# A change to a kernel

A Trainium2 kernel in Tile. Each change is traced through the code before it is run; then its result is given, and at the end why.

## The inputs

From the reference program:

~~~python
D_MODEL = 1024
BATCH = 1
SEQ = 1024
DEPTH = 2
N_MIXERS = 2
N_META = 16
POOL_WINDOWS = (2, 4, 8, 16)
N_POOL_GROUPS = len(POOL_WINDOWS)
POOL_GC = D_MODEL // N_POOL_GROUPS
HEAD_DIM = 64
N_HEADS = D_MODEL // (2 * HEAD_DIM)
V_DIM = 2 * HEAD_DIM
Q_BLOCK = 128
N_BUCKETS = 32
MAX_DISTANCE = 128
D_FF = ((8 * D_MODEL + 3 * 256 - 1) // (3 * 256)) * 256
N_POOL_LAYERS = (DEPTH + 1) // 2
N_ATTN_LAYERS = DEPTH // 2
RMS_EPS = 1e-6
NEG_INF = -1e30
kernel_name = "hybrid_pool_diffattn_swiglu"
_drawn_inputs = setup_inputs
def setup_inputs(seed: int = 0) -> dict:
    key = jax.random.key(seed)
    ks = jax.random.split(key, 20)
    f32 = jnp.float32
    nrm = lambda k, s, sc: jax.random.normal(k, s, f32) * sc
    D, F = D_MODEL, D_FF
    return {
        "x": nrm(ks[0], (BATCH, SEQ, D), 1.0),
        "meta_tokens": nrm(ks[1], (N_META, D), 1.0),
        "rel_bias": nrm(ks[2], (N_BUCKETS, N_HEADS), 0.5),
        "mix_norm_g": 1.0 + nrm(ks[3], (DEPTH, D), 0.05),
        "ffn_norm_g": 1.0 + nrm(ks[4], (DEPTH, D), 0.05),
        "pool_w": nrm(ks[5], (N_POOL_LAYERS, N_POOL_GROUPS, POOL_GC, POOL_GC), POOL_GC ** -0.5),
        "pool_scale": 1.0 + nrm(ks[6], (N_POOL_LAYERS, D), 0.1),
        "attn_w_qkv": nrm(ks[7], (N_ATTN_LAYERS, D, 3 * D), D ** -0.5),
        "attn_w_o": nrm(ks[8], (N_ATTN_LAYERS, D, D), D ** -0.5),
        "lambda_q1": nrm(ks[9], (N_ATTN_LAYERS, HEAD_DIM), 0.1),
        "lambda_k1": nrm(ks[10], (N_ATTN_LAYERS, HEAD_DIM), 0.1),
        "lambda_q2": nrm(ks[11], (N_ATTN_LAYERS, HEAD_DIM), 0.1),
        "lambda_k2": nrm(ks[12], (N_ATTN_LAYERS, HEAD_DIM), 0.1),
        "subln_g": 1.0 + nrm(ks[13], (N_ATTN_LAYERS, V_DIM), 0.05),
        "ffn_w_gate": nrm(ks[14], (DEPTH, D, F), D ** -0.5),
        "ffn_w_up": nrm(ks[15], (DEPTH, D, F), D ** -0.5),
        "ffn_w_down": nrm(ks[16], (DEPTH, F, D), F ** -0.5),
        "final_norm_g": 1.0 + nrm(ks[17], (D,), 0.05),
    }
def setup_inputs(seed=0):
    import zlib
    import numpy as np
    out = dict(_drawn_inputs(seed))
    spreads = {}
    factors = {}
    for name, (base, spread) in spreads.items():
        noise = np.random.default_rng([zlib.crc32(name.encode()), seed]).standard_normal(out[name].shape)
        drawn = base * np.exp(spread * noise) if base else spread * noise
        out[name] = __import__('jax').numpy.asarray(drawn.astype(out[name].dtype))
    for name, factor in factors.items():
        out[name] = (out[name] * factor).astype(out[name].dtype)
    return out
~~~

## The kernel

This version passes the check below. Parts that the changes do not touch are left out, as marked.

~~~python
import math
from contextlib import ExitStack
import numpy as np
import concourse.bass as bass
import concourse.tile as tile
from concourse import mybir
F32 = mybir.dt.float32
F32R = mybir.dt.float32r
AF = mybir.ActivationFunctionType
ALU = mybir.AluOpType
AX = mybir.AxisListType
P = 128
D = 1024
KT = D // P
N_META = 16
SEQ = 1024
L = SEQ + N_META
F = 2816
FT = F // P
NH = 8
HD = 64
WC = (348, 348, 344)
C0 = (0, 348, 696)
NCH = 3
WMAX = 348
HALO = 16
KB = 116
NKB = 9
NBUCK = 32
MAXDIST = 128
EPS = 1e-6
NEG = -1e30
LAMBDA_INIT = 0.8 - 0.6 * math.exp(-0.3 * 1)
BW = 240
NU = BW + P - 1
# ... lines 36 to 41 stand in the diff
        nc = self.nc
        self.const = ctx.enter_context(tc.tile_pool(name="const", bufs=1))
        self.xnp = ctx.enter_context(tc.tile_pool(name="xnp", bufs=6))
        self.wp = ctx.enter_context(tc.tile_pool(name="wp", bufs=4))
        self.psA = ctx.enter_context(tc.tile_pool(name="psA", bufs=2, space=bass.MemoryType.PSUM))
        self.psB = ctx.enter_context(tc.tile_pool(name="psB", bufs=4, space=bass.MemoryType.PSUM))
        c = self.const
        self.ident = c.tile([P, P], F32, name="ident")
        self.ones = c.tile([P, P], F32, name="ones")
        self.vec = c.tile([P, 49], F32, name="vec")
        self.eps = c.tile([P, 1], F32, name="eps")
        self.flip = c.tile([P, P], F32, name="flip")
# ... lines 54 to 59 stand in the diff
    def psb(self, nm):
# ... lines 61 to 67 stand in the diff
        nc.sync.dma_start(raw, src)
# ... lines 69 to 75 stand in the diff
        wh, wl = w
        xh, xl = x
# ... lines 78 to 124 stand in the diff
    def open_ffn_pools(self, ctx):
        tc = self.tc
        self.hp = ctx.enter_context(tc.tile_pool(name="hp", bufs=1, reuse_waits="tile"))
        self.dp = ctx.enter_context(tc.tile_pool(name="dp", bufs=4, reuse_waits="tile"))
        self.fp = ctx.enter_context(tc.tile_pool(name="fp", bufs=7, reuse_waits="tile"))
        self.tp = ctx.enter_context(tc.tile_pool(name="tp", bufs=2, reuse_waits="tile"))
    def mix_gen(self, c, mx, pw, r):
        nc = self.nc
        w = WC[c]
        h = self.hs[c]
        hr = self.xnp.tile([P, KT, WMAX + HALO], F32, tag="xx", name=f"hr_{c}")
# ... lines 136 to 140 left out
        src = {}
        def window(g):
            win = 2 << g
            eng = nc.gpsimd if g == 3 else nc.vector
# ... lines 145 to 166 left out
        for g in range(4):
# ... lines 168 to 175 left out
            for kk in range(2):
                k = 2 * g + kk
                t = x[:, kk, HALO : HALO + w]
                ph = self.fp.tile([P, WMAX], F32R, tag="ah", name=f"ph_{c}_{k}")
                pl = self.fp.tile([P, WMAX], F32R, tag="al", name=f"pl_{c}_{k}")
                nc.scalar.copy(ph[:, :w], t)
                eng = nc.gpsimd if kk and g < 3 else nc.vector
                eng.tensor_tensor(pl[:, :w], t, ph[:, :w].bitcast(F32), op=ALU.subtract)
                pp.append((ph[:, :w], pl[:, :w]))
            yield
            wv = [t.rearrange("p (g k n) -> p g k n", g=2, k=2) for t in pw[g // 2]]
            for mm in range(2):
                m = 2 * g + mm
                ps = self.psb(f"pm_{c}_{m}")
                for kk in range(2):
                    ww = [t[:, g % 2, kk, mm * P : mm * P + P] for t in wv]
# ... lines 192 to 198 stand in the diff
        def phase_a(f, c, g, u):
            a, b = rng[c]
            w = b - a
            xh, xl = xn[c]
            ps = self.psa(f"gu_{l}_{f}_{c}")
            for s, wt in ((0, g), (1, u)):
                for k in range(KT):
                    ww = [t[:, k * P : k * P + P] for t in wt]
# ... lines 207 to 215 stand in the diff
            nc.scalar.copy(ah[:, :w], at[:, :w])
            nc.vector.tensor_tensor(al[:, :w], at[:, :w], ah[:, :w].bitcast(F32), op=ALU.subtract)
            acts[f, c] = (ah[:, :w], al[:, :w])
        def phase_b(j, fs, c):
            a, b = rng[c]
            w = b - a
            h = self.hs[c]
            for m in range(KT):
                ps = self.psb(f"y_{l}_{j}_{c}_{m}")
                for i, f in enumerate(fs):
                    ww = [t[:, m * P : m * P + P] for t in down[f]]
                    self.mm3(ps[:, :w], ww, acts[f, c], i == 0, i == len(fs) - 1)
                nc.vector.tensor_tensor(h[:, m, a:b], h[:, m, a:b], ps[:, :w], op=ALU.add)
                yield
        def load_gu(f, eng=None):
            return (
                self.load_w(ap["gate"][l * FT + f], self.wp, f"g{l}_{f}", "w", eng),
                self.load_w(ap["up"][l * FT + f], self.wp, f"u{l}_{f}", "w", eng),
# ... lines 234 to 279 stand in the diff
        self.vdram = tc.dram_tile((NH, NU + 1), F32, name="vdram")
        self.lam = c.tile([P, 1], F32, name="lam")
        self.subg = c.tile([P, 1], F32, name="subg")
        with tc.tile_pool(name="su", bufs=1) as su:
            rb = su.tile([NBUCK + 1, NH], F32, name="rb")
            oh = su.tile([NBUCK + 1, NU + 1], F32, name="oh")
# ... lines 286 to 288 left out
            ps = self.psb("ps_bias")
            nc.tensor.matmul(ps[:NH, : NU + 1], rb, oh, start=True, stop=True)
            vs = su.tile([NH, NU + 1], F32, name="vs")
            nc.vector.tensor_copy(vs, ps[:NH, : NU + 1])
# ... lines 293 to 296 left out
            pr = su.tile([P, 2, HD], F32, name="pr")
# ... lines 298 to 303 left out
            nc.vector.scalar_tensor_tensor(self.lam, ex[:, 0:1], LAMBDA_INIT, ex[:, 1:2], op0=ALU.add, op1=ALU.subtract)
            nc.vector.tensor_scalar(self.subg, self.gcol("subg", 0), 1.0 - LAMBDA_INIT, None, op0=ALU.mult)
    def load_bias(self, h):
        raw = self.ap_pool.tile([P, BW], F32, tag="vt", bufs=2, name=f"braw_{h}")
        base = self.vdram[h : h + 1, :BW]
        src = bass.AP(tensor=base.tensor, offset=base.offset, ap=[[1, P], [1, BW]])
        self.nc.sync.dma_start(raw, src)
        ps = self.psb(f"bflip_{h}")
        self.nc.tensor.matmul(ps[:, :BW], self.flip, raw, start=True, stop=True)
        t = self.ap_pool.tile([P, BW], F32, tag="bias", name=f"bias_{h}")
        self.nc.scalar.copy(t, ps[:, :BW])
# ... lines 315 to 331 stand in the diff
        wt = s["w"][wi]
        if c == 1 and wi < 2:
            self.proj_w(h, s, wi + 1)
        a = N_META if (wi == 0 and c == 0) else 0
        b = WC[c]
        xh, xl = xn[c]
        ps = self.psb(f"pj_{h}_{wi}_{c}")
# ... lines 339 to 372 stand in the diff
        w = nk // nseg
        if nseg == 1:
            t = self.psa(f"s_{h}_{i}")
# ... lines 376 to 391 stand in the diff
        ssum = self.sp.tile([P, 2], F32, tag="ssum", name=f"ssum_{h}_{i}")
        E = []
        rs = self.sp.tile([P, 2], F32, tag="rs", name=f"rs_{h}_{i}")
        E = [None, None]
        for m in (1, 0):
            tail = main[m][:, nseg - 1, w - bw : w]
            nc.vector.tensor_tensor(tail, tail, bias, op=ALU.add)
            nm = negm[:, m : m + 1]
            nc.vector.tensor_reduce(nm, main[m], op=ALU.max, axis=AX.XY, negate=True)
            if k0:
                nm2 = self.sp.tile([P, 2], F32, tag="nm2", name=f"nm2_{h}_{m}")
# ... lines 403 to 409 stand in the diff
            if k0:
                s2 = self.sp.tile([P, 1], F32, tag="s2", name=f"s2_{h}_{m}")
                nc.scalar.activation(e[:, :k0], ovf[m], AF.Exp, bias=nm, accum_out=s2)
                nc.vector.tensor_tensor(sm, sm, s2, op=ALU.add)
            nc.vector.reciprocal(rs[:, m : m + 1], sm)
            if m:
                nc.vector.tensor_tensor(rs[:, 1:2], rs[:, 1:2], self.lam, op=ALU.mult)
                nc.gpsimd.tensor_scalar(e[:, :n], e[:, :n], rs[:, 1:2], 1.0, op0=ALU.mult, op1=ALU.mult)
            E[m] = e
        nc.vector.scalar_tensor_tensor(E[0][:, :n], E[0][:, :n], rs[:, 0:1], E[1][:, :n], op0=ALU.mult, op1=ALU.subtract)
        nb = -(-n // KB)
        end = min(nb * KB, L)
        if end > n:
            nc.gpsimd.memset(E[0][:, n:end], 0.0)
        return E[0]
    def flip_a(self, h, i, a):
# ... lines 426 to 433 stand in the diff
            for j, (kb, rows) in enumerate(grp):
                nc.tensor.transpose(pt[:rows, j, :], a[:, kb * KB : kb * KB + rows], self.ident)
            rows = grp[0][1]
            assert all(r == rows for _, r in grp)
            hv = ah[:rows, b0 : b0 + len(grp), :]
            nc.scalar.copy(hv, pt[:rows, : len(grp), :])
            nc.vector.tensor_tensor(al[:rows, b0 : b0 + len(grp), :], pt[:rows, : len(grp), :], hv.bitcast(F32), op=ALU.subtract)
        return ah, al
    def attend(self, h, s, i, aa, o8, ssq):
        nc = self.nc
# ... lines 444 to 462 stand in the diff
        nc.scalar.activation(sq, o8[:, i, :], AF.Square, accum_out=ssq[:, i : i + 1])
    def finish_head(self, h, o8, ssq):
        nc = self.nc
        st = self.sp.tile([P, 8], F32, tag="ost", name=f"ost_{h}")
        nc.scalar.activation(st, ssq, AF.Sqrt, bias=self.eps, scale=1.0 / (2 * HD))
        r8 = self.sp.tile([P, 8], F32, tag="r8", name=f"r8_{h}")
        nc.vector.reciprocal(r8, st)
        nc.gpsimd.tensor_tensor(o8, o8, r8.unsqueeze(2).to_broadcast([P, 8, P]), op=ALU.mult)
        return o8
    def store_head(self, h, o8, ox, rng):
        nc = self.nc
        if ox is None:
            oh = self.ap_pool.tile([P, SEQ], F32R, tag="oh", bufs=1, name=f"oh_{h}")
            ol = self.ap_pool.tile([P, SEQ], F32R, tag="ol", bufs=1, name=f"ol_{h}")
        for j in range(2):
            pt = self.psb(f"ot_{h}_{j}")
            for t in range(4):
                nc.tensor.transpose(pt[:, t * P : t * P + P], o8[:, 4 * j + t, :], self.ident)
            lo, hi = 512 * j, 512 * j + 512
            if ox is None:
                pieces = [(lo, hi, oh[:, lo:hi], ol[:, lo:hi])]
            else:
                pieces = []
                for c in range(NCH):
                    a, b = rng[c]
                    o = C0[c] + a - N_META
                    p0, p1 = max(lo, o), min(hi, o + b - a)
                    if p0 < p1:
                        pieces.append((p0, p1, *[t[:, NH - 1, a + p0 - o : a + p1 - o] for t in ox[c]]))
            for p0, p1, hv, lv in pieces:
                src = pt[:, p0 - lo : p1 - lo]
                nc.scalar.activation(hv, src, AF.Copy, scale=self.subg)
                nc.vector.scalar_tensor_tensor(lv, src, self.subg, hv.bitcast(F32), op0=ALU.mult, op1=ALU.subtract)
        if ox is None:
            nc.sync.dma_start(self.odram[h, 0], oh.bitcast(F32))
            nc.sync.dma_start(self.odram[h, 1], ol.bitcast(F32))
    def load_ox(self, c, rng):
        nc = self.nc
        a, b = rng[c]
        o = C0[c] + a - N_META
        pair = []
        for hl in range(2):
            t = self.xnp.tile([P, KT, WMAX + HALO], F32R, tag="xx", name=f"ox_{c}_{hl}")
            for h0, h1 in ((0, 6), (6, 7)):
# ... lines 507 to 601 stand in the diff
        tail = [(N_META, WC[0]), (0, WC[1]), (0, WC[2])]
        self.hdram = hdram = tc.dram_tile((NCH, P, KT, WMAX), F32, name="hdram")
        with ExitStack() as fctx:
            self.open_ffn_pools(fctx)
            self.hs = self.new_h("0")
            def load_x(c):
                src = ap["x"][:, KT * C0[c] : KT * (C0[c] + WC[c])].rearrange("p (k n) -> p k n", k=KT)
                for k0 in (0, 4):
                    nc.sync.dma_start(self.hs[c][:, k0 : k0 + 4, : WC[c]], src[:, k0 : k0 + 4, :])
            self.cnt = self.const.tile([P, 4, HALO], F32, name="cnt")
# ... lines 612 to 662 stand in the diff
    large = max_exact + (np.log(nf / np.float32(max_exact)) / np.float32(math.log(MAXDIST / max_exact)) * np.float32(NBUCK - max_exact)).astype(np.int32)
    large = np.minimum(large, NBUCK - 1)
    return np.where(n < max_exact, n, large)
def constants():
    onehot = np.zeros((NBUCK + 1, NU + 1), np.float32)
    delta = (NU - 1 - np.arange(NU)) - (P - 1)
    for x, d in enumerate(delta):
# ... lines 670 to 687 left out
def kernel(**inputs):
# ... lines 689 to 694 left out
    xt = np.concatenate([v["meta_tokens"], v["x"][0]], axis=0).T.reshape(KT, P, L).transpose(1, 0, 2)
    xt = np.concatenate([xt[:, :, C0[c] : C0[c] + WC[c]].reshape(P, -1) for c in range(NCH)], axis=1)
# ... lines 697 to 727 left out
~~~

## The check

Each version is built for the chip and then run in the instruction-level simulator with its race detector on. The run must end, and the outputs must be finite and agree with the reference within bounds. A version can fail by a data race, a semaphore race, a deadlock, NaN or inf, wrong values, a read of memory that it has not written, or a refusal by the build. The simulator fills memory that was never written with NaN and refuses most reads of bytes that still belong to an earlier tile. Tile gives a tile its slot at its first write; tiles of one tag take their slots in the order in which the code first writes them, while other ready work may be reordered; a deadlock over slots is found when the kernel is built. The race detector takes semaphore waits and drains, with what follows from them, as order. Queue order serves between TensorE's matmuls and transposes, except in the row-tile case below; on another engine it does not order a compute instruction's write after an earlier compute instruction's read, whatever the distance. It also counts as data races, when nothing orders them, two engines on one PSUM bank and 32-partition quadrant, reads included; two matmuls from different row tiles of one tiling mode into one bank and quadrant; and two Pool instructions in which different Q7 cores both read or both write the same 16 partitions, the cores being counted from each operand's start partition. A wait on an engine's compute instruction covers its earlier compute instructions. Most reads of SBUF or PSUM bytes last written under another tensor's name are refused, padding included.

## Change 1, to the kernel above

~~~diff
--- before.py
+++ after.py
@@ -36,6 +36,18 @@
 VCOLS = {"mix0": 0, "ffn0": 8, "mix1": 16, "ffn1": 24, "fin": 32, "pscale": 40, "subg": 48}
 def kblocks(n):
     return [(b, min(KB, L - b * KB)) for b in range(-(-n // KB))]
+def drain(*gens):
+    gens = list(gens)
+    while gens:
+        for g in list(gens):
+            if next(g, gens) is gens:
+                gens.remove(g)
+def fill(gen, n):
+    for _ in range(n):
+        next(gen, None)
+def seq(*gens):
+    for g in gens:
+        yield from g
 class Trunk:
     def __init__(self, ctx, tc, ap):
         self.ctx, self.tc, self.nc, self.ap = ctx, tc, tc.nc, ap
@@ -54,6 +66,7 @@
         nc.vector.memset(self.ones, 1.0)
         nc.vector.memset(self.eps, EPS)
         self.hs = None
+        self.pre = {0: {"w": {}}}
     def gcol(self, nm, k):
         o = VCOLS[nm] + k
         return self.vec[:, o : o + 1]
@@ -61,7 +74,7 @@
         return self.psB.tile([P, 512], F32, tag="b", name=nm)
     def psa(self, nm):
         return self.psA.tile([P, 2, 512], F32, tag="a", name=nm)
-    def load_w(self, src, pool, nm, tag, eng=None):
+    def load_w(self, src, pool, nm, tag, eng=None, pieces=1):
         nc = self.nc
         eng = eng or nc.vector
         raw = self.wp.tile([P, D], F32, tag="raw", bufs=2, name=f"raw_{nm}")
@@ -69,7 +82,9 @@
         wh = pool.tile([P, D], F32R, tag=f"{tag}h", name=f"{nm}_h")
         wl = pool.tile([P, D], F32R, tag=f"{tag}l", name=f"{nm}_l")
         nc.scalar.copy(wh, raw)
-        eng.tensor_tensor(wl, raw, wh.bitcast(F32), op=ALU.subtract)
+        step = D // pieces
+        for o in range(0, D, step):
+            eng.tensor_tensor(wl[:, o : o + step], raw[:, o : o + step], wh[:, o : o + step].bitcast(F32), op=ALU.subtract)
         return wh, wl
     def mm3(self, out, w, x, first, last):
         nc = self.nc
@@ -78,47 +93,62 @@
         nc.tensor.matmul(out, wh, xh, start=first, stop=False)
         nc.tensor.matmul(out, wh, xl, start=False, stop=False)
         nc.tensor.matmul(out, wl, xh, start=False, stop=last)
-    def rstd(self, h, a, b, nm, npe=2):
+    def rstd_gen(self, out, h, a, b, nm, lag=9):
         nc = self.nc
         w = b - a
-        ps = self.psb(f"ms_{nm}")
-        acc = self.tp.tile([P, WMAX], F32, tag="acc", name=f"acc_{nm}")
-        nacc = KT - npe
+        acc = self.tp.tile([P, WMAX], F32, tag="acc", bufs=3, name=f"acc_{nm}")
         for k in range(KT):
             sq = self.tp.tile([P, WMAX], F32, tag="sq", bufs=3, name=f"sq_{nm}_{k}")
             nc.scalar.activation(sq[:, :w], h[:, k, a:b], AF.Square)
-            if k >= nacc:
-                nc.tensor.matmul(ps[:, :w], self.ones, sq[:, :w], start=k == 0, stop=k == KT - 1)
-            elif k == 0:
+            if k == 0:
                 prev = sq
             else:
                 x = prev if k == 1 else acc
-                nc.gpsimd.tensor_tensor(acc[:, :w], x[:, :w], sq[:, :w], op=ALU.add)
-                if k == nacc - 1:
-                    nc.tensor.matmul(ps[:, :w], self.ones, acc[:, :w], start=True, stop=npe == 0)
-        nc.scalar.activation(acc[:, :w], ps[:, :w], AF.Sqrt, bias=self.eps, scale=1.0 / D)
-        r = self.tp.tile([P, WMAX], F32, tag="rstd", bufs=3, name=f"rstd_{nm}")
-        nc.vector.reciprocal(r[:, :w], acc[:, :w])
-        return r
-    def norm_gen(self, out, h, c, a, b, g, nm, npe=2, npool=3):
+                eng = nc.gpsimd if lag else nc.vector
+                eng.tensor_tensor(acc[:, :w], x[:, :w], sq[:, :w], op=ALU.add)
+        for _ in range(lag):
+            yield
+        ps = self.psb(f"ms_{nm}")
+        blk = [(j, min(KB, w - j)) for j in range(0, w, KB)]
+        ncol = len(blk)
+        rows = min(n for _, n in blk)
+        st = self.tp.tile([P, 2, 4], F32, tag="st", bufs=2, name=f"st_{nm}")
+        for j, (o, n) in enumerate(blk):
+            nc.tensor.matmul(ps[:n, j : j + 1], acc[:, o : o + n], self.ones[:, 0:1], start=True, stop=True)
+        parts = [(0, ncol, KB)] if rows == KB else [(0, ncol - 1, KB), (ncol - 1, ncol, rows)]
+        for c0, c1, n in parts:
+            nc.scalar.activation(st[:n, 0, c0:c1], ps[:n, c0:c1], AF.Sqrt, bias=self.eps[:n], scale=1.0 / D)
+            nc.vector.reciprocal(st[:n, 1, c0:c1], st[:n, 0, c0:c1])
+        yield
+        pr = self.psb(f"mr_{nm}")
+        for j, (o, n) in enumerate(blk):
+            nc.tensor.matmul(pr[:, o : o + n], st[:n, 1, j : j + 1].to_broadcast([n, P]), self.ident[:n, :n], start=True, stop=True)
+        nc.scalar.copy(acc[:, :w], pr[:, :w])
+        out[nm] = acc
+    def rstd(self, h, a, b, nm, lag=0):
+        out = {}
+        drain(self.rstd_gen(out, h, a, b, nm, lag))
+        return out[nm]
+    def norm_gen(self, out, h, c, a, b, g, nm, lag=9, npool=3):
         nc = self.nc
         w = b - a
-        r = self.rstd(h, a, b, nm, npe)
+        o = {}
+        yield from self.rstd_gen(o, h, a, b, nm, lag)
+        r = o[nm]
         yield
         xh = self.xnp.tile([P, KT, WMAX + HALO], F32R, tag="xx", name=f"xh_{nm}")
         xl = self.xnp.tile([P, KT, WMAX + HALO], F32R, tag="xx", name=f"xl_{nm}")
         for k in range(KT):
-            t = self.tp.tile([P, WMAX], F32, tag="sq", bufs=3, name=f"xt_{nm}_{k}")
+            t = self.tp.tile([P, WMAX], F32, tag="xt", bufs=3, name=f"xt_{nm}_{k}")
             nc.vector.scalar_tensor_tensor(t[:, :w], h[:, k, a:b], self.gcol(g, k), r[:, :w], op0=ALU.mult, op1=ALU.mult)
             nc.scalar.copy(xh[:, k, a:b], t[:, :w])
             eng = nc.gpsimd if (k % 2 == 1 and k // 2 < npool) else nc.vector
             eng.tensor_tensor(xl[:, k, a:b], t[:, :w], xh[:, k, a:b].bitcast(F32), op=ALU.subtract)
             yield
         out[c] = (xh, xl)
-    def norm_split(self, h, c, a, b, g, nm, npe=2, npool=3):
+    def norm_split(self, h, c, a, b, g, nm, lag=9, npool=3):
         out = {}
-        for _ in self.norm_gen(out, h, c, a, b, g, nm, npe, npool):
-            pass
+        drain(self.norm_gen(out, h, c, a, b, g, nm, lag, npool))
         return out[c]
     def new_h(self, nm):
         return [self.hp.tile([P, KT, WMAX], F32, tag=f"h{c}", name=f"h{c}_{nm}") for c in range(NCH)]
@@ -192,7 +222,7 @@
                     self.mm3(ps[:, :w], ww, pp[kk], kk == 0, kk == 1)
                 nc.vector.scalar_tensor_tensor(h[:, m, :w], ps[:, :w], self.gcol("pscale", m), h[:, m, :w], op0=ALU.mult, op1=ALU.add)
             yield
-    def ffn(self, l, xn, rng, done, head=None, hook=None, nf=2):
+    def ffn(self, l, xn, rng, done, head=None, hook=None, tailhook=None, nf=2):
         nc, ap = self.nc, self.ap
         chunks = [list(range(i, min(i + nf, FT))) for i in range(0, FT, nf)]
         acts, down = {}, {}
@@ -207,9 +237,9 @@
                     self.mm3(ps[:, s, :w], ww, (xh[:, k, a:b], xl[:, k, a:b]), k == 0, k == KT - 1)
                     if k % 2:
                         yield
-            st = self.tp.tile([P, WMAX], F32, tag="silu", name=f"s_{l}_{f}_{c}")
+            st = self.tp.tile([P, WMAX], F32, tag="silu", bufs=3, name=f"s_{l}_{f}_{c}")
             nc.scalar.activation(st[:, :w], ps[:, 0, :w], AF.Silu)
-            at = self.tp.tile([P, WMAX], F32, tag="act", name=f"a_{l}_{f}_{c}")
+            at = st
             nc.vector.tensor_tensor(at[:, :w], ps[:, 1, :w], st[:, :w], op=ALU.mult)
             ah = self.fp.tile([P, WMAX], F32R, tag="ah", name=f"ah_{l}_{f}_{c}")
             al = self.fp.tile([P, WMAX], F32R, tag="al", name=f"al_{l}_{f}_{c}")
@@ -234,46 +264,37 @@
             )
         def load_d(f, eng=None):
             down[f] = self.load_w(ap["down"][l * FT + f], self.dp, f"d{l}_{f}", "d", eng)
-        def run(*gens):
-            gens = list(gens)
-            while gens:
-                for g in list(gens):
-                    if next(g, self) is self:
-                        gens.remove(g)
-        def seq(*gens):
-            for g in gens:
-                yield from g
         for j, fs in enumerate(chunks):
             first, last = j == 0, j == len(chunks) - 1
             if first or last:
-                eng = nc.gpsimd if first else None
+                eng = None
                 ws = {f: load_gu(f, eng) for f in fs}
                 for f in fs:
                     load_d(f, eng)
             if first:
                 for c in range(NCH):
                     main = seq(*[phase_a(f, c, *ws[f]) for f in fs], phase_b(j, fs, c))
-                    run(main, *([head(c + 1)] if head and c + 1 < NCH else []))
+                    drain(main, *([head(c + 1)] if head and c + 1 < NCH else []))
                 if hook:
                     hook()
             elif last:
-                for c in range(NCH):
-                    run(*[seq(*[phase_a(f, c, *ws[f]) for f in fs])])
-                    if c == 1:
-                        run(phase_b(j, fs, 0))
-                        done(0)
-                        run(phase_b(j, fs, 1))
-                        done(1)
-                run(phase_b(j, fs, NCH - 1))
-                done(NCH - 1)
+                aa = [seq(*[phase_a(f, c, *ws[f]) for f in fs]) for c in range(NCH)]
+                bb = [phase_b(j, fs, c) for c in range(NCH)]
+                drain(seq(aa[0], aa[1], bb[0]))
+                drain(bb[1], done(0))
+                drain(aa[2], done(1))
+                if tailhook:
+                    tailhook()
+                drain(bb[2])
+                drain(done(2))
             else:
                 for f in fs:
                     ws = load_gu(f)
                     load_d(f)
                     for c in range(NCH):
-                        run(phase_a(f, c, *ws))
+                        drain(phase_a(f, c, *ws))
                 for c in range(NCH):
-                    run(phase_b(j, fs, c))
+                    drain(phase_b(j, fs, c))
     def setup_bias(self):
         nc, ap, tc = self.nc, self.ap, self.tc
         c = self.const
@@ -315,17 +336,16 @@
         return t
     def attn_prep(self, h):
         s = self.pre.pop(h, {"w": {}})
-        s["bias"] = self.load_bias(h)
         pl = self.ap_pool
-        s["qh"] = pl.tile([P, L], F32R, tag="qh", name=f"qh_{h}")
-        s["ql"] = pl.tile([P, L], F32R, tag="ql", name=f"ql_{h}")
-        s["kh"] = pl.tile([P, L], F32R, tag="kh", name=f"kh_{h}")
+        for m in range(2):
+            s["qs", m] = pl.tile([P, SEQ], F32R, tag=f"qs{m}", name=f"qs{m}_{h}")
+            s["kd", m] = pl.tile([P, L], F32R, tag=f"kd{m}", name=f"kd{m}_{h}")
         s["kl"] = pl.tile([P, L], F32R, tag="kl", name=f"kl_{h}")
         s["vhl"] = pl.tile([KB, NKB, 2 * P], F32R, tag="vhl", name=f"vhl_{h}")
         return s
     def proj_w(self, h, s, wi):
         if wi not in s["w"]:
-            s["w"][wi] = self.load_w(self.ap["wqkv"][wi * NH + h], self.wp, f"w{wi}_{h}", "w")
+            s["w"][wi] = self.load_w(self.ap["wqkv"][wi * NH + h], self.wp, f"w{wi}_{h}", "w", self.nc.gpsimd if h else None, 4)
     def proj_step(self, h, s, xn, step):
         nc, ap = self.nc, self.ap
         wi, c = divmod(step, NCH)
@@ -339,34 +359,60 @@
         for k in range(KT):
             ww = [t[:, k * P : k * P + P] for t in wt]
             self.mm3(ps[:, : b - a], ww, (xh[:, k, a:b], xl[:, k, a:b]), k == 0, k == KT - 1)
+            if k % 2:
+                yield
         o, w = C0[c] + a, b - a
+        half = [slice(HD * m, HD * m + HD) for m in range(2)]
         if wi == 0:
-            qh, ql = s["qh"][:, o : o + w], s["ql"][:, o : o + w]
-            nc.scalar.activation(qh, ps[:, :w], AF.Copy, scale=HD ** -0.5)
-            nc.vector.scalar_tensor_tensor(ql, ps[:, :w], HD ** -0.5, qh.bitcast(F32), op0=ALU.mult, op1=ALU.subtract)
+            o -= N_META
+            sc = HD ** -0.5
+            for m in range(2):
+                own, oth = half[m], half[1 - m]
+                q = s["qs", m]
+                nc.scalar.activation(q[own, o : o + w], ps[own, :w], AF.Copy, scale=sc)
+                nc.vector.scalar_tensor_tensor(q[oth, o : o + w], ps[own, :w], sc, q[own, o : o + w].bitcast(F32), op0=ALU.mult, op1=ALU.subtract)
         elif wi == 1:
-            kh, kl = s["kh"][:, o : o + w], s["kl"][:, o : o + w]
-            nc.scalar.copy(kh, ps[:, :w])
-            nc.vector.tensor_tensor(kl, ps[:, :w], kh.bitcast(F32), op=ALU.subtract)
+            for m in range(2):
+                own, oth = half[m], half[1 - m]
+                k = s["kd", m]
+                nc.scalar.copy(k[own, o : o + w], ps[own, :w])
+                nc.vector.tensor_tensor(s["kl"][own, o : o + w], ps[own, :w], k[own, o : o + w].bitcast(F32), op=ALU.subtract)
+            if c == NCH - 1:
+                for m in range(2):
+                    own, oth = half[m], half[1 - m]
+                    k = s["kd", m].bitcast(F32)
+                    nc.sync.dma_start(k[oth, :], k[own, :])
         else:
             vt = self.ap_pool.tile([P, WMAX], F32, tag="vt", bufs=2, name=f"vt_{h}_{c}")
             nc.scalar.copy(vt[:, :w], ps[:, :w])
-            pt = self.psb(f"vtr_{h}_{c}").rearrange("p (b n) -> p b n", n=P)
-            bl = kblocks(L)[3 * c : 3 * c + 3]
-            for i, (kb, rows) in enumerate(bl):
-                nc.tensor.transpose(pt[:rows, i, :], vt[:, i * KB : i * KB + rows], self.ident)
-            full = 3 if c < 2 else 2
-            parts = [(0, full, KB)] + ([(2, 3, L - 8 * KB)] if c == 2 else [])
-            for i0, i1, rows in parts:
-                vh = s["vhl"][:rows, 3 * c + i0 : 3 * c + i1, 0:P]
-                vl = s["vhl"][:rows, 3 * c + i0 : 3 * c + i1, P : 2 * P]
-                nc.scalar.copy(vh, pt[:rows, i0:i1, :])
-                nc.vector.tensor_tensor(vl, pt[:rows, i0:i1, :], vh.bitcast(F32), op=ALU.subtract)
+            s["vt", c] = vt
+    def v_split(self, h, s, c):
+        nc = self.nc
+        vt = s.pop(("vt", c))
+        pt = self.psb(f"vtr_{h}_{c}").rearrange("p (b n) -> p b n", n=P)
+        for i, (kb, rows) in enumerate(kblocks(L)[3 * c : 3 * c + 3]):
+            nc.tensor.transpose(pt[:rows, i, :], vt[:, i * KB : i * KB + rows], self.ident)
+        full = 3 if c < 2 else 2
+        parts = [(0, full, KB)] + ([(2, 3, L - 8 * KB)] if c == 2 else [])
+        for i0, i1, rows in parts:
+            vh = s["vhl"][:rows, 3 * c + i0 : 3 * c + i1, 0:P]
+            vl = s["vhl"][:rows, 3 * c + i0 : 3 * c + i1, P : 2 * P]
+            nc.scalar.copy(vh, pt[:rows, i0:i1, :])
+            nc.vector.tensor_tensor(vl, pt[:rows, i0:i1, :], vh.bitcast(F32), op=ALU.subtract)
+    def proj_gen(self, h, s, xn, order):
+        for wi, c in order:
+            drain(self.proj_step(h, s, xn, wi * NCH + c))
+            yield
+        while True:
+            yield
+    def v_pending(self, h, s):
+        for c in range(NCH):
+            if ("vt", c) in s:
+                self.v_split(h, s, c)
     def scores(self, h, s, i):
         nc = self.nc
         pl = self.ap_pool
         n = N_META + P * (i + 1)
-        q0 = N_META + P * i
         nk = n if i < 7 else n - N_META
         k0 = n - nk
         nseg = 1 if nk <= 512 else 2
@@ -376,16 +422,24 @@
             main = [t[:, m : m + 1, :w] for m in range(2)]
         else:
             main = [self.psa(f"s{m}_{h}_{i}")[:, :, :w] for m in range(2)]
-        ovf = [self.psb(f"so{m}_{h}")[:, :N_META] for m in range(2)] if k0 else None
-        def score(outs, ka, kb):
-            for pi, (qq, kk) in enumerate((("qh", "kh"), ("qh", "kl"), ("ql", "kh"))):
-                for m in range(2):
-                    r = slice(HD * m, HD * m + HD)
-                    nc.tensor.matmul(outs[m], s[qq][r, q0 : q0 + P], s[kk][r, ka:kb], start=pi == 0, stop=pi == 2)
+        if k0:
+            so = self.psb(f"so_{h}")
+            ovf = [so[:, 32 * m : 32 * m + N_META] for m in range(2)]
+        qsl = slice(P * i, P * i + P)
+        def score(out, m, ka, kb, low):
+            r = slice(HD * m, HD * m + HD)
+            if low:
+                nc.tensor.matmul(out, s["qs", m][r, qsl], s["kl"][r, ka:kb], start=False, stop=True)
+            else:
+                nc.tensor.matmul(out, s["qs", m][:, qsl], s["kd", m][:, ka:kb], start=True, stop=False)
         for g in range(nseg):
-            score([main[m][:, g, :] for m in range(2)], k0 + g * w, k0 + (g + 1) * w)
+            for low in (False, True):
+                for m in (1, 0):
+                    score(main[m][:, g, :], m, k0 + g * w, k0 + (g + 1) * w, low)
         if k0:
-            score(ovf, 0, N_META)
+            for m in (1, 0):
+                for low in (False, True):
+                    score(ovf[m], m, 0, N_META, low)
         bw = min(BW, n)
         bias = s["bias"][:, BW - bw :]
         negm = self.sp.tile([P, 2], F32, tag="negm", name=f"negm_{h}_{i}")
@@ -403,7 +457,7 @@
                 nc.vector.tensor_reduce(nm2[:, 0:1], ovf[m], op=ALU.max, axis=AX.X, negate=True)
                 nc.vector.tensor_tensor(nm2[:, 1:2], nm2[:, 0:1], nm, op=ALU.min)
                 nm = nm2[:, 1:2]
-            e = pl.tile([P, NKB * KB], F32, tag=f"e{m}", name=f"e{m}_{h}_{i}")
+            e = pl.tile([P, NKB * KB], F32, tag=f"e{m}", bufs=2 - m, name=f"e{m}_{h}_{i}")
             ev = e[:, k0:n].rearrange("p (g w) -> p g w", g=nseg)
             sm = ssum[:, m : m + 1]
             nc.scalar.activation(ev, main[m], AF.Exp, bias=nm, accum_out=sm)
@@ -426,8 +480,8 @@
         nc = self.nc
         n = N_META + P * (i + 1)
         bl = kblocks(n)
-        ah = self.ap_pool.tile([KB, NKB, P], F32R, tag="ath", name=f"ath_{h}_{i}")
-        al = self.ap_pool.tile([KB, NKB, P], F32R, tag="atl", name=f"atl_{h}_{i}")
+        ah = self.ap_pool.tile([KB, NKB, P], F32R, tag="ath", bufs=1, name=f"ath_{h}_{i}")
+        al = self.ap_pool.tile([KB, NKB, P], F32R, tag="atl", bufs=1, name=f"atl_{h}_{i}")
         for b0 in range(0, len(bl), 4):
             grp = bl[b0 : b0 + 4]
             pt = self.psb(f"at_{h}_{i}_{b0}").rearrange("p (b n) -> p b n", n=P)
@@ -444,19 +498,15 @@
         ah, al = aa
         bl = kblocks(N_META + P * (i + 1))
         po = self.psb(f"o_{h}_{i}")
-        for j, (kb, rows) in enumerate(bl):
-            v = s["vhl"][:rows, kb, :]
-            last = j == len(bl) - 1
-            def full(stop):
-                nc.tensor.matmul(po[:, : 2 * P], ah[:rows, kb, :], v, start=j == 0, stop=stop)
-            def part():
-                nc.tensor.matmul(po[:, :P], al[:rows, kb, :], v[:, :P], start=False, stop=False)
-            if last:
-                part()
-                full(True)
-            else:
-                full(False)
-                part()
+        nl = len(bl) - 1
+        def full(j):
+            kb, rows = bl[j]
+            nc.tensor.matmul(po[:, : 2 * P], ah[:rows, kb, :], s["vhl"][:rows, kb, :], start=j == 0, stop=j == nl)
+        for j in range(nl):
+            full(j)
+        for kb, rows in bl:
+            nc.tensor.matmul(po[:, :P], al[:rows, kb, :], s["vhl"][:rows, kb, :P], start=False, stop=False)
+        full(nl)
         nc.scalar.copy(o8[:, i, :], po[:, P : 2 * P])
         nc.vector.tensor_tensor(o8[:, i, :], po[:, :P], o8[:, i, :], op=ALU.add)
         sq = self.sp.tile([P, P], F32, tag="osq", bufs=1, name=f"osq_{h}_{i}")
@@ -507,95 +557,126 @@
                 nc.sync.dma_start(t[:, h0:h1, a:b].bitcast(F32), self.odram[h0:h1, hl, :, o : o + b - a].rearrange("h p n -> p h n"))
             pair.append(t)
         return pair
-    def wo_early(self, m, ox, rng):
+    def wo_early_gen(self, oxs, rng):
         nc = self.nc
         a, b = rng[0]
         w = b - a
-        wt = self.load_w(self.ap["wo"][m], self.wp, f"woe_{m}", "w", nc.gpsimd)
-        hx = self.ap_pool.tile([P, WMAX], F32, tag="hx", name=f"hx_{m}")
-        nc.sync.dma_start(hx[:, :w], self.hdram[0, :, m, a:b])
-        ps = self.psb(f"woe_{m}")
-        for k in range(NH - 1):
-            ww = [t[:, k * P : k * P + P] for t in wt]
-            self.mm3(ps[:, :w], ww, [t[:, k, a:b] for t in ox], k == 0, k == NH - 2)
-        nc.vector.tensor_tensor(hx[:, :w], hx[:, :w], ps[:, :w], op=ALU.add)
-        nc.sync.dma_start(self.hdram[0, :, m, a:b], hx[:, :w])
+        for m in range(KT):
+            wt = self.load_w(self.ap["wo"][m], self.wp, f"woe_{m}", "w", nc.gpsimd if m % 2 else nc.vector)
+            hx = self.ap_pool.tile([P, WMAX], F32, tag="hx", name=f"hx_{m}")
+            nc.sync.dma_start(hx[:, :w], self.hdram[0, :, m, a:b])
+            ps = self.psb(f"woe_{m}")
+            ox = oxs[0]
+            for k in range(NH - 1):
+                ww = [t[:, k * P : k * P + P] for t in wt]
+                self.mm3(ps[:, :w], ww, [t[:, k, a:b] for t in ox], k == 0, k == NH - 2)
+                if k in (1, 3):
+                    yield
+            nc.vector.tensor_tensor(hx[:, :w], hx[:, :w], ps[:, :w], op=ALU.add)
+            nc.sync.dma_start(self.hdram[0, :, m, a:b], hx[:, :w])
+            yield
     def attention(self, xn, rng):
         tc = self.tc
         self.odram = tc.dram_tile((NH, 2, P, SEQ), F32, name="odram")
         with tc.tile_pool(name="att", bufs=2, reuse_waits="tile") as apool, tc.tile_pool(name="att_s", bufs=4, reuse_waits="tile") as sp:
             self.ap_pool, self.sp = apool, sp
-            self.pre = {}
             cur = self.attn_prep(0)
-            for wi in range(3):
-                self.proj_w(0, cur, wi)
-            for c in range(NCH):
-                for wi in range(3):
-                    self.proj_step(0, cur, xn, wi * NCH + c)
+            pj = self.proj_gen(0, cur, xn, [(wi, c) for c in range(NCH) for wi in range(3)])
+            for n in range(3 * NCH + 1):
+                next(pj)
+                if n % 3 == 0:
+                    self.v_pending(0, cur)
+            cur["bias"] = self.load_bias(0)
             a = self.scores(0, cur, 0)
-            pend = None
-            ox = None
+            prev = None
+            ox = []
             for h in range(NH):
-                nxt = self.attn_prep(h + 1) if h + 1 < NH else None
-                if h == 0:
-                    self.proj_w(1, nxt, 0)
+                nxt = None
+                if h + 1 < NH:
+                    nxt = self.attn_prep(h + 1)
+                    if h == 0:
+                        self.proj_w(1, nxt, 0)
+                    filler = self.proj_gen(h + 1, nxt, xn, [(wi, c) for wi in range(3) for c in range(NCH)])
+                    plan = [1, 1, 1, 1, 1, 1, 1, 2]
+                else:
+                    filler = self.wo_early_gen(ox, rng)
+                    plan = [0, 0, 0, 4, 4, 4, 4, 4]
                 o8 = apool.tile([P, 8, P], F32, tag="o8", name=f"o8_{h}")
                 ssq = sp.tile([P, 8], F32, tag="ssq", name=f"ssq_{h}")
                 for i in range(8):
+                    n = plan[i]
                     if i < 7:
                         an = self.scores(h, cur, i + 1)
                     elif nxt is not None:
                         an = self.scores(h + 1, nxt, 0)
+                    if nxt is not None:
+                        self.v_pending(h + 1, nxt)
+                    elif i == 0:
+                        self.v_pending(h, cur)
+                    fill(filler, n)
+                    if prev is not None:
+                        self.attend(*prev)
+                        if prev[2] == 7:
+                            self.finish_head(prev[0], *prev[4:])
                     aa = self.flip_a(h, i, a)
-                    if i == 6 and h + 2 < NH:
+                    if i == 1 and h:
+                        self.store_head(h - 1, prev_o8, None, rng)
+                    if i == 2 and nxt is None:
+                        ox.append(self.load_ox(0, rng))
+                    if i == 4 and nxt is not None:
+                        nxt["bias"] = self.load_bias(h + 1)
+                    if i == 5 and h + 2 < NH:
                         self.pre[h + 2] = {"w": {}}
                         self.proj_w(h + 2, self.pre[h + 2], 0)
-                    if nxt is not None:
-                        self.proj_step(h + 1, nxt, xn, i)
-                        if i == 7:
-                            self.proj_step(h + 1, nxt, xn, 8)
-                    elif i >= 2:
-                        if i == 2:
-                            ox = [self.load_ox(c, rng) for c in range(NCH)]
-                        self.wo_early(i - 2, ox[0], rng)
-                    self.attend(h, cur, i, aa, o8, ssq)
+                    prev = (h, cur, i, aa, o8, ssq)
                     a = an
-                    if i == 1 and pend is not None:
-                        self.store_head(*pend, None, rng)
-                self.finish_head(h, o8, ssq)
-                pend = (h, o8)
+                prev_o8 = o8
                 cur = nxt
-            for m in (6, 7):
-                self.wo_early(m, ox[0], rng)
-            self.store_head(*pend, ox, rng)
+            fill(filler, 2)
+            self.attend(*prev)
+            self.finish_head(prev[0], *prev[4:])
+            fill(filler, 99)
+            for c in range(1, NCH):
+                ox.append(self.load_ox(c, rng))
+            self.store_head(NH - 1, prev_o8, ox, rng)
         return ox
-    def wo_tail(self, ox, rng):
-        nc, ap = self.nc, self.ap
-        wr = self.load_w(ap["wo7"], self.wp, "wo7", "w")
+    def wo_gen(self, c, ms, ox, rng, ws):
+        nc = self.nc
+        a, b = rng[c]
+        w = b - a
+        h = self.hs[c]
+        for m in ms:
+            if m not in ws:
+                pool, tag = (self.wp, "w") if m < 4 else (self.dp, "d")
+                ws[m] = self.load_w(self.ap["wo"][m], pool, f"wo_{m}", tag)
+            ps = self.psb(f"wo_{c}_{m}")
+            for k in range(KT):
+                ww = [t[:, k * P : k * P + P] for t in ws[m]]
+                self.mm3(ps[:, :w], ww, [t[:, k, a:b] for t in ox[c]], k == 0, k == KT - 1)
+                if k % 4 == 3:
+                    yield
+            nc.vector.tensor_tensor(h[:, m, a:b], h[:, m, a:b], ps[:, :w], op=ALU.add)
+    def wo_last(self, ox, rng):
+        nc = self.nc
+        wr = self.load_w(self.ap["wo7"], self.dp, "wo7", "d")
         a, b = rng[0]
         w = b - a
+        h = self.hs[0]
+        yield
         for m in range(KT):
             ps = self.psb(f"wot_{m}")
             self.mm3(ps[:, :w], [t[:, m * P : m * P + P] for t in wr], [t[:, NH - 1, a:b] for t in ox[0]], True, True)
-            h = self.hs[0]
             nc.vector.tensor_tensor(h[:, m, a:b], h[:, m, a:b], ps[:, :w], op=ALU.add)
-        xn = [self.norm_split(self.hs[0], 0, a, b, "ffn1", "f10")]
-        ws = []
-        for m in range(KT):
-            pool, tag = (self.wp, "w") if m < 4 else (self.dp, "d")
-            ws.append(self.load_w(ap["wo"][m], pool, f"wo_{m}", tag))
-        for c in range(1, NCH):
-            a, b = rng[c]
-            w = b - a
-            h = self.hs[c]
-            for m in range(KT):
-                ps = self.psb(f"wo_{c}_{m}")
-                for k in range(KT):
-                    ww = [t[:, k * P : k * P + P] for t in ws[m]]
-                    self.mm3(ps[:, :w], ww, [t[:, k, a:b] for t in ox[c]], k == 0, k == KT - 1)
-                nc.vector.tensor_tensor(h[:, m, a:b], h[:, m, a:b], ps[:, :w], op=ALU.add)
-            xn.append(self.norm_split(h, c, a, b, "ffn1", f"f1{c}"))
-        return xn
+            if m % 2:
+                yield
+    def wo_tail(self, ox, rng):
+        xn, ws = {}, {}
+        def norm(c):
+            return self.norm_gen(xn, self.hs[c], c, *rng[c], "ffn1", f"f1{c}")
+        drain(self.wo_gen(1, range(0, 3), ox, rng, ws))
+        drain(self.wo_gen(1, range(3, 8), ox, rng, ws), seq(self.wo_last(ox, rng), norm(0)))
+        drain(self.wo_gen(2, range(0, 8), ox, rng, ws), norm(1))
+        return xn, norm(2)
     def run(self):
         nc, tc, ap = self.nc, self.tc, self.ap
         full = [(0, w) for w in WC]
@@ -612,51 +693,62 @@
             warm = self.const.tile([P, 1], F32, name="warm")
             nc.scalar.activation(warm, self.eps, AF.Sqrt)
             load_x(0)
+            nc.sync.dma_start(self.ident, ap["ident"])
             nc.sync.dma_start(self.vec, ap["vecs"])
             nc.sync.dma_start(self.cnt, ap["cnt"])
             pw = [self.load_w(ap["pw"][j], self.dp, f"pw{j}", "d") for j in range(2)]
             load_x(1)
             load_x(2)
-            nc.sync.dma_start(self.ident, ap["ident"])
             nc.sync.dma_start(self.flip, ap["flip"])
             xn0, xn1 = {}, {}
             mctx = ExitStack()
             mx = mctx.enter_context(tc.tile_pool(name="mx", bufs=2, reuse_waits="tile"))
-            rs = {0: self.rstd(self.hs[0], 0, WC[0], "m00", KT)}
+            rs = {0: self.rstd(self.hs[0], 0, WC[0], "m00")}
             def head(c):
                 w = WC[c]
                 yield from self.mix_gen(c, mx, pw, rs[c])
-                yield from self.norm_gen(xn0, self.hs[c], c, 0, w, "ffn0", f"f0{c}", KT)
+                yield from self.norm_gen(xn0, self.hs[c], c, 0, w, "ffn0", f"f0{c}", 0 if c == 0 else 3)
             def hook():
                 mctx.close()
                 self.setup_bias()
             def done(c):
-                xn1[c] = self.norm_split(self.hs[c], c, 0, WC[c], "mix1", f"m1{c}")
+                yield from self.norm_gen(xn1, self.hs[c], c, 0, WC[c], "mix1", f"m1{c}")
                 nc.sync.dma_start(hdram[c, :, :, : WC[c]], self.hs[c][:, :, : WC[c]])
             for n, _ in enumerate(head(0)):
                 if n in (3, 6):
                     c = n // 3
-                    rs[c] = self.rstd(self.hs[c], 0, WC[c], f"m0{c}", KT)
-            self.ffn(0, xn0, full, done, head, hook)
-        xn = [xn1[c] for c in range(NCH)]
-        ox = self.attention(xn, tail)
+                    rs[c] = self.rstd(self.hs[c], 0, WC[c], f"m0{c}", 1)
+            def tailhook():
+                for wi in range(3):
+                    self.proj_w(0, self.pre[0], wi)
+            self.ffn(0, xn0, full, done, head, hook, tailhook)
+        ox = self.attention(xn1, tail)
         with ExitStack() as fctx:
             self.open_ffn_pools(fctx)
             self.hs = self.new_h("1")
-            for c in range(NCH):
+            for c in (1, 0, 2):
                 nc.sync.dma_start(self.hs[c][:, :, : WC[c]], hdram[c, :, :, : WC[c]])
-            xn1 = self.wo_tail(ox, tail)
+            xn1, side = self.wo_tail(ox, tail)
             def final(c):
                 a, b = tail[c]
                 w = b - a
                 h = self.hs[c]
-                r = self.rstd(h, a, b, f"fin{c}", KT if c == NCH - 1 else 2)
+                ro = {}
+                yield from self.rstd_gen(ro, h, a, b, f"fin{c}", 0 if c == NCH - 1 else 9)
+                r = ro[f"fin{c}"]
+                yield
                 o = C0[c] + a - N_META
                 for k in range(KT):
-                    nc.vector.scalar_tensor_tensor(h[:, k, a:b], h[:, k, a:b], self.gcol("fin", k), r[:, :w], op0=ALU.mult, op1=ALU.mult)
+                    hk = h[:, k, a:b]
+                    if k in (1, 4):
+                        nc.scalar.activation(hk, hk, AF.Copy, scale=self.gcol("fin", k))
+                        nc.gpsimd.tensor_tensor(hk, hk, r[:, :w], op=ALU.mult)
+                    else:
+                        nc.vector.scalar_tensor_tensor(hk, hk, self.gcol("fin", k), r[:, :w], op0=ALU.mult, op1=ALU.mult)
+                    yield
                     if k % 2:
                         nc.sync.dma_start(ap["out"].rearrange("(k p) n -> p k n", p=P)[:, k - 1 : k + 1, o : o + w], h[:, k - 1 : k + 1, a:b])
-            self.ffn(1, xn1, tail, final)
+            self.ffn(1, xn1, tail, final, lambda c: side if c == 1 else iter(()))
 def t5_bucket(n):
     max_exact = NBUCK // 2
     nf = np.maximum(n, max_exact).astype(np.float32)
~~~

### Trace

1. The hunks, in the diff's order.
 - Module helpers `drain`, `fill`, `seq`, and `self.pre = {0: {"w": {}}}`.
 - `load_w`: `pieces`, which splits the `wl` subtract.
 - `rstd_gen`: tags `acc` (3), `st` (2), two `psb` tiles `ms_` and `mr_`, reads `ones[:, 0:1]` and `ident`. The tag `rstd` is gone, and `xt` (3) is new.
 - `ffn`: tag `silu` gets 3 buffers, `at = st`, the last chunk is reordered, `tailhook` is added.
 - `attn_prep`: `qs0/qs1` [128,1024], `kd0/kd1` and `kl` [128,1040], `vhl`. The bias load moves.
 - `proj_step` becomes a generator, V work moves to `v_split` through `s["vt", c]`, and `proj_gen` and `v_pending` are new.
 - `scores`: a 128-row matmul plus a 64-row matmul, one bank `so_` for both overflow outputs, `e1` with one buffer.
 - `flip_a`: `ath` and `atl` with one buffer. `attend`: matmul order.
 - `wo_early_gen`, `attention` with `plan`, `fill`, `prev`; `wo_gen`, `wo_last`, `wo_tail`; `run`, `final`.

2. `rstd_gen` operands. For w = 348 the blocks are 116, 116, 116; for 344 they are 116, 116, 112; for 332 they are 116, 116, 100. `acc[:, o:o+n]` stationary with `ones[:, 0:1]` gives the column sum on n partitions. `parts` reads exactly the written rows, so `st` has no unwritten read. The second matmul multiplies the broadcast value by `ident[:n, :n]` and yields the per-column value on 128 partitions. `ident` is now loaded before `rs = {0: ...}`, which closes its source. Each matmul is a complete group with `start=True, stop=True`, so clearing bits in the bank harms nothing.

3. Can `acc` with 3 buffers block? First writes run m00, m01 (n = 3), m02 (n = 6), f00. The fourth needs one released: `mix_gen(0)` takes `rs[0]` and is exhausted before `norm_gen` of f00 begins. Then f01 follows `mix_gen(1)`, the user of m01. This closes.

4. The last FFN chunk. `xx` has 6 slots, all held by f00, f01, f02. `drain(bb[1], done(0))` writes `xh_m10` after `aa[0]` finished with f00. `drain(aa[2], done(1))` takes f01's pair after `aa[1]`. `done(2)` follows `aa[2]`. The `acts` tiles number at most 6 of 7. `tailhook` loads three weights in `w` once `aa[2]` has used the gate and up tiles. No wait points forward.

5. Space. Attention pool, bytes per partition: q and k tiles go from 4·2·4160 = 33280 to 2·(8192 + 8320 + 4160) = 41344; `e` from 16704 to 12528; `ath/atl` from 18432 to 9216. The net change is −5328. In `tp`, 12 wide tiles stay 12 and `st` adds 64 bytes. No refusal is indicated.

6. Score values. `q[own]` holds the high part and `q[oth]` the low part; `kd[own]` holds kh and `k[oth, :]` gets a DMA copy of it. The full matmul gives qh·kh + ql·kh, and the low one adds qh·kl over `r`. Columns of `qs`: c = 0 writes 0..332, c = 1 writes 332..680, c = 2 writes 680..1024. `kd` is covered 0..1040 before the DMA at c = 2. Values close.

7. Row tiles in the shared bank. Does `so_` put row tile 64 and row tile 0 of one mode into one bank? The order is full m=1, low m=1 (rows 64–127), full m=0, low m=0 (rows 0–63). The Trainium skill's PSUM page states that TensorE writes from different row tiles of one tiling mode collide. Here a 128-row matmul, which uses both row halves and writes the same bank, stands between the two. Every neighbouring pair shares rows, and queue order chains them. In `main`, m = 0 and m = 1 lie in different banks. The chain makes a race unlikely, with some doubt left.

8. Slots in attention. `e0` has 2: `a` and `an`, and `flip_a` reads `a` before the next `scores`. `e1` lives only inside `scores`. `ath_i` is read by `attend(*prev)` before `flip_a` writes the next. `o8_{h}` is first written at i = 1, when `o8_{h-1}` is the only other one live; its `store_head` comes the same trip. `wo_early_gen` can hold one of 4 `b` banks across a yield; the rest run in the other three, given slots from a free pool.

9. V chunks of head 0. Ten `next(pj)` calls run with `v_pending` at n = 0, 3, 6, 9. Step 2 sets `("vt", 0)`, split at n = 3; step 5 sets 1, split at n = 6; step 8 sets 2, split at n = 9. All nine blocks of `vhl_0` are written.

10. V chunks of head 1, made while h = 0. The order is `[(wi, c) for wi in range(3) for c in range(NCH)]`, so V is steps 6, 7, 8. `plan = [1, 1, 1, 1, 1, 1, 1, 2]` gives steps 0..6 at i = 0..6 and steps 7 and 8 at i = 7. The order in a trip is `self.v_pending(h + 1, nxt)`, then `fill(filler, n)`. At i = 6 the fill sets `("vt", 0)`. At i = 7 `v_pending` splits chunk 0, and then the fill sets `("vt", 1)` and `("vt", 2)`. Nothing more is split in that trip.

11. Does the next head pick these two up? At h = 1, `cur` is head 1's state and `nxt = self.attn_prep(2)`. Since `nxt is not None`, the call is `self.v_pending(2, nxt)`, which looks only in head 2's dictionary. `elif i == 0: self.v_pending(h, cur)` runs only when `nxt` is None, which is h = 7. No call in `attend`, `flip_a`'s changed lines or `scores`' changed lines touches `("vt", c)`. So `vhl_1` blocks 3..8 are never written; the same holds for heads 2 to 6. Head 7 alone is rescued.

12. Which read meets it? `attend(1, cur, 2, ...)` has n = 16 + 384 = 400 and four blocks. `full(3)` reads `s["vhl"][:52, 3, :]`, with `rows` from `min(KB, L - b * KB)` = 116 in fact, since `kblocks` does not clip at n. These are partitions 0..115 of block 3. `vhl_1` takes the second slot of its tag, and nothing under that name wrote block 3. The bytes are unwritten or carry an earlier FFN-pool tensor's data. Correction to the row count above: 116 rows, not 52; the finding stays.

13. Could a deadlock come earlier from the unsplit `vt` tiles? `vt_1_1` and `vt_1_2` have only the `nc.scalar.copy` write as accessor, so their release waits on nothing later. `load_bias(2)` can take a `vt` slot. No cycle is seen.

14. Tail. `side` (norm 2) is drained as `head(1)` beside c = 0, before phase c = 2 reads `xn[2]`. The pairs f10, f11, f12 take slots of `ox[0]`, `ox[1]`, `ox[2]` after their last readers. `final` uses GpSimd on SBUF only. These close.

15. Weighing. The missing split in heads 1 to 6 is in the traced program order and does not depend on the schedule; its first meeting is the read of `vhl_1` block 3 in head 1, trip i = 2. The shared `so_` bank is only a faint possibility. The forecast is a refused read of bytes never written under that tile's name, ahead of any NaN or wrong value.

Verdict before the run: it reads memory that it has not written, or goes out of bounds (chance of passing: 4 in 100).

### Result

The version failed with a data race.

~~~text
PsumBankConflict: PSUM bank conflict (core 0): PE WRITE(so_0_8150) and the earlier PE WRITE(so_0_8150) both use PSUM bank 7, partitions 0-31, and nothing orders them: the earlier instruction is PE instruction #5443 and engine PE is only synchronized with PE instructions through #5414. PSUM collision: two Tensor Engine matmuls from different row tiles (stationary operands at SBUF partitions 64 and 0, tiling mode 64x128) write the same PSUM bank quadrant (partitions 0-127 and 0-127) without ordering. The PE array runs different row tiles of one tiling mode concurrently; on trn2 this is NRT error 1004 (PSUM_COLLISION) at 4 or more fp32 columns per matmul and silently wrong sums at 1-2 columns.
Prior Instruction I-8160 :  PE Matmult out=[dt.float32@so_0_8150_set+32:[[512, 128], [1, 16]]] in=[dt.float32r@kl_0_7332_set+66560:[[1040, 64], [1, 16]], dt.float32r@qs1_0_7330_set+66432:[[1024, 64], [1, 128]]] start_tensor_calc=False stop_tensor_calc=True tile_size=(64, 128) tile_position=(64, 0) 
Current Instruction I-8162 :  PE Matmult out=[dt.float32@so_0_8150_set:[[512, 128], [1, 16]]] in=[dt.float32r@kl_0_7332_set:[[1040, 64], [1, 16]], dt.float32r@qs0_0_7328_set+896:[[1024, 64], [1, 128]]] start_tensor_calc=False stop_tensor_calc=True tile_size=(64, 128) tile_position=(0, 0)  update:S[PE_49]+=4
~~~

## Why change 1 failed

Another version passed the same check. Against the failing version:

~~~diff
--- before.py
+++ after.py
@@ -423,8 +423,7 @@
         else:
             main = [self.psa(f"s{m}_{h}_{i}")[:, :, :w] for m in range(2)]
         if k0:
-            so = self.psb(f"so_{h}")
-            ovf = [so[:, 32 * m : 32 * m + N_META] for m in range(2)]
+            ovf = [self.psb(f"so{m}_{h}")[:, :N_META] for m in range(2)]
         qsl = slice(P * i, P * i + P)
         def score(out, m, ka, kb, low):
             r = slice(HD * m, HD * m + HD)
@@ -609,10 +608,10 @@
                         an = self.scores(h, cur, i + 1)
                     elif nxt is not None:
                         an = self.scores(h + 1, nxt, 0)
-                    if nxt is not None:
+                    if i == 0:
+                        self.v_pending(h, cur)
+                    elif nxt is not None:
                         self.v_pending(h + 1, nxt)
-                    elif i == 0:
-                        self.v_pending(h, cur)
                     fill(filler, n)
                     if prev is not None:
                         self.attend(*prev)
~~~

`ovf = [so[:, 32 * m : 32 * m + N_META] for m in range(2)]` puts both overflow outputs in one PSUM tile, hence one bank. With `for m in (1, 0)` outside `for low in (False, True)`, the order is full m=1, low m=1, full m=0, low m=0. The low matmuls have 64-row stationary operands at partitions 64 and 0. Those are I-8160, writing `so_0` at +32, and I-8162, writing it at 0; columns differ, bank 7 and the quadrants do not.

The deciding rule stands in the check, the message and the Trainium skill's PSUM page: TensorE queue order does not cover different row tiles of one tiling mode in one bank and quadrant. PE is synchronised only through #5414, short of #5443. The 128-row matmul that the code issues between them is evidently not counted as order.

The repair's `self.psb(f"so{m}_{h}")` gives each m its own bank, as in the earlier passing kernel, where the row halves even alternated. That removes the shared bank, so it cures the conflict.

The skill page measures error 1004 for such colliding writes at 4 or more columns, and these have 16. Harm here is unclear; not run on a chip.

The trace in hindsight. Step 7 found the exact place and closed it wrongly: "Every neighbouring pair shares rows, and queue order chains them." It assumed that order passes through the full m=0 matmul. The check exempts row tiles from queue order, and no semaphore wait stands between the two low matmuls. Giving `so` two 64-row writers at partitions 64 and 0 was visible in `score`, whose `r` depends on `m`.

Steps 10 to 12 found a second fault that the printed code supports: chunks 1 and 2 of heads 1 to 6 are never split. It was not run to its failure, because `so_0` is written in head 0, in `scores` for i = 7, before head 1 attends. The passing version removes it with `if i == 0: self.v_pending(h, cur)`. Step 15 ranked that fault first, called the shared bank only a faint possibility, and never placed `so_0` in the trace order.

Step 12 names the right call, but step 15 mistimes it as trip i = 2: with `prev`, `attend(1, cur, 2, ...)` is called in trip i = 3.

To carry over. When a change packs outputs of matmuls with different stationary start partitions into one PSUM bank, compare every pair of the same tiling mode, not only neighbours. Do not take an intervening full-height matmul as order unless a stated rule says so.
